# A change to a kernel

A Trainium2 kernel in Tile. Each change is traced through the code before it is run; then its result is given, and at the end why.

## The reference

~~~python
import math
import jax, jax.numpy as jnp
from jax import lax
import numpy as np
D_MODEL = 2048
BATCH = 1
SEQ = 1024
DEPTH = 1
N_MIXERS = 3
HEAD_DIM = 64
N_HEADS = D_MODEL // HEAD_DIM
BRANCH = N_HEADS * HEAD_DIM
N_KV_A = N_HEADS // 8
KV_A = N_KV_A * HEAD_DIM
WINDOW = 128
BLOCK = 128
NORM_EPS = 1e-6
NEG = -1e30
A_COLS = BRANCH + 2 * KV_A + BRANCH
B_COLS = 4 * BRANCH
C_COLS = 4 * BRANCH + N_HEADS
kernel_name = "hybrid_swa_stickbreak_fox_trunk"
def _n_layers_of(kind):
    return sum(1 for i in range(DEPTH) if i % N_MIXERS == kind)
def _alibi_slopes(n):
    return jnp.asarray(2.0 ** (-8.0 * np.arange(1, n + 1, dtype=np.float32) / n), dtype=jnp.float32)
def rmsnorm(x, g):
    xf = x.astype(jnp.float32)
    r = lax.rsqrt(jnp.mean(xf * xf, axis=-1, keepdims=True) + NORM_EPS)
    return (xf * r * g.astype(jnp.float32)).astype(x.dtype)
def swa_sink_mixer(h, w_in, sinks):
    B, S, _ = h.shape
    nb = S // BLOCK
    G = N_HEADS // N_KV_A
    q, k, v, z = jnp.split(h @ w_in, [BRANCH, BRANCH + KV_A, BRANCH + 2 * KV_A], axis=-1)
    q = q.reshape(B, nb, BLOCK, N_KV_A, G, HEAD_DIM).astype(jnp.float32)
    k = k.reshape(B, nb, BLOCK, N_KV_A, HEAD_DIM).astype(jnp.float32)
    v = v.reshape(B, nb, BLOCK, N_KV_A, HEAD_DIM).astype(jnp.float32)
    def band(a):
        prev = jnp.concatenate([jnp.zeros_like(a[:, :1]), a[:, :-1]], axis=1)
        return jnp.concatenate([prev, a], axis=2)
    kb, vb = band(k), band(v)
    scores = jnp.einsum('bnqhgd,bnkhd->bnhgqk', q, kb) * (HEAD_DIM ** -0.5)
    qi = jnp.arange(BLOCK)[:, None]
    kj = jnp.arange(2 * BLOCK)[None, :]
    dist = (qi + BLOCK - kj).astype(jnp.float32)
    s_pos = jnp.arange(nb)[:, None, None] * BLOCK - BLOCK + kj[None]
    valid = (dist >= 0) & (dist < WINDOW) & (s_pos >= 0)
    slopes = _alibi_slopes(N_HEADS).reshape(N_KV_A, G)
    scores = scores - slopes[:, :, None, None] * dist
    scores = jnp.where(valid[None, :, None, None], scores, NEG)
    sink = sinks.astype(jnp.float32).reshape(N_KV_A, G)
    sink_col = jnp.broadcast_to(sink[None, None, :, :, None, None], scores.shape[:-1] + (1,))
    p = jax.nn.softmax(jnp.concatenate([scores, sink_col], axis=-1), axis=-1)[..., :-1]
    o = jnp.einsum('bnhgqk,bnkhd->bnqhgd', p, vb).reshape(B, S, BRANCH)
    return o, z
def stick_breaking_mixer(h, w_in):
    B, S, _ = h.shape
    nb = S // BLOCK
    q, k, v, z = jnp.split(h @ w_in, 4, axis=-1)
    q = q.reshape(B, nb, BLOCK, N_HEADS, HEAD_DIM).transpose(1, 0, 3, 2, 4).astype(jnp.float32)
    k = k.reshape(B, S, N_HEADS, HEAD_DIM).astype(jnp.float32)
    v = v.reshape(B, S, N_HEADS, HEAD_DIM).astype(jnp.float32)
    s_pos = jnp.arange(S)
    scale = HEAD_DIM ** -0.5
    def block(args):
        qb, n = args
        t_pos = n * BLOCK + jnp.arange(BLOCK)
        logits = jnp.einsum('bhqd,bshd->bhqs', qb, k) * scale
        before = s_pos[None, :] < t_pos[:, None]
        log_fail = jnp.where(before, jax.nn.log_sigmoid(-logits), 0.0)
        incl = lax.cumsum(log_fail, axis=3, reverse=True)
        suffix = jnp.concatenate([incl[..., 1:], jnp.zeros_like(incl[..., :1])], axis=-1)
        a = jnp.where(before, jnp.exp(jax.nn.log_sigmoid(logits) + suffix), 0.0)
        return jnp.einsum('bhqs,bshd->bqhd', a, v)
    o = lax.map(block, (q, jnp.arange(nb)))
    o = o.transpose(1, 0, 2, 3, 4).reshape(B, S, BRANCH)
    return o, z
def forgetting_mixer(h, w_in, b_f):
    B, S, _ = h.shape
    nb = S // BLOCK
    q, k, v, z, f_logit = jnp.split(h @ w_in, [BRANCH, 2 * BRANCH, 3 * BRANCH, 4 * BRANCH], axis=-1)
    log_f = jax.nn.log_sigmoid(f_logit.astype(jnp.float32) + b_f.astype(jnp.float32))
    cum = lax.cumsum(log_f, axis=1).transpose(0, 2, 1)
    q = q.reshape(B, nb, BLOCK, N_HEADS, HEAD_DIM).transpose(1, 0, 3, 2, 4).astype(jnp.float32)
    cq = cum.reshape(B, N_HEADS, nb, BLOCK).transpose(2, 0, 1, 3)
    k = k.reshape(B, S, N_HEADS, HEAD_DIM).astype(jnp.float32)
    v = v.reshape(B, S, N_HEADS, HEAD_DIM).astype(jnp.float32)
    s_pos = jnp.arange(S)
    scale = HEAD_DIM ** -0.5
    def block(args):
        qb, cqb, n = args
        t_pos = n * BLOCK + jnp.arange(BLOCK)
        logits = jnp.einsum('bhqd,bshd->bhqs', qb, k) * scale + cqb[..., :, None] - cum[:, :, None, :]
        causal = s_pos[None, :] <= t_pos[:, None]
        p = jax.nn.softmax(jnp.where(causal, logits, NEG), axis=-1)
        return jnp.einsum('bhqs,bshd->bqhd', p, v)
    o = lax.map(block, (q, cq, jnp.arange(nb)))
    o = o.transpose(1, 0, 2, 3, 4).reshape(B, S, BRANCH)
    return o, z
def setup_inputs(seed: int = 0) -> dict:
    key = jax.random.key(seed)
    ks = jax.random.split(key, 12)
    n_a, n_b, n_c = _n_layers_of(0), _n_layers_of(1), _n_layers_of(2)
    f32 = jnp.float32
    nrm = jax.random.normal
    return {
        "x": nrm(ks[0], (BATCH, SEQ, D_MODEL), f32),
        "g_pre": 1.0 + 0.02 * nrm(ks[1], (DEPTH, D_MODEL), f32),
        "g_post": 1.0 + 0.02 * nrm(ks[2], (DEPTH, D_MODEL), f32),
        "w_in_a": nrm(ks[3], (n_a, D_MODEL, A_COLS), f32) * D_MODEL ** -0.5,
        "w_out_a": nrm(ks[4], (n_a, BRANCH, D_MODEL), f32) * BRANCH ** -0.5,
        "sinks_a": 0.5 * nrm(ks[5], (n_a, N_HEADS), f32),
        "w_in_b": nrm(ks[6], (n_b, D_MODEL, B_COLS), f32) * D_MODEL ** -0.5,
        "w_out_b": nrm(ks[7], (n_b, BRANCH, D_MODEL), f32) * BRANCH ** -0.5,
        "w_in_c": nrm(ks[8], (n_c, D_MODEL, C_COLS), f32) * D_MODEL ** -0.5,
        "b_f_c": 1.0 + 5.0 * jax.random.uniform(ks[9], (n_c, N_HEADS), f32),
        "w_out_c": nrm(ks[10], (n_c, BRANCH, D_MODEL), f32) * BRANCH ** -0.5,
    }
def reference(x, g_pre, g_post, w_in_a, w_out_a, sinks_a, w_in_b, w_out_b, w_in_c, b_f_c, w_out_c):
    for i in range(DEPTH):
        kind, j = i % N_MIXERS, i // N_MIXERS
        h = rmsnorm(x, g_pre[i])
        if kind == 0:
            o, z = swa_sink_mixer(h, w_in_a[j], sinks_a[j])
            w_out = w_out_a[j]
        elif kind == 1:
            o, z = stick_breaking_mixer(h, w_in_b[j])
            w_out = w_out_b[j]
        else:
            o, z = forgetting_mixer(h, w_in_c[j], b_f_c[j])
            w_out = w_out_c[j]
        y = (o.astype(z.dtype) * jax.nn.silu(z)) @ w_out
        x = x + rmsnorm(y, g_post[i])
    return x
_drawn_inputs = setup_inputs
def setup_inputs(seed=0):
    import zlib
    import numpy as np
    out = dict(_drawn_inputs(seed))
    spreads = {}
    factors = {}
    for name, (base, spread) in spreads.items():
        noise = np.random.default_rng([zlib.crc32(name.encode()), seed]).standard_normal(out[name].shape)
        drawn = base * np.exp(spread * noise) if base else spread * noise
        out[name] = __import__('jax').numpy.asarray(drawn.astype(out[name].dtype))
    for name, factor in factors.items():
        out[name] = (out[name] * factor).astype(out[name].dtype)
    return out
~~~

## The kernel

This version passes the check below. Parts that the changes do not touch are left out, as marked.

~~~python
from contextlib import ExitStack
import numpy as np
import concourse.bass as bass
import concourse.tile as tile
from concourse import mybir
from concourse.masks import make_identity
from concourse._compat import with_exitstack
F32 = mybir.dt.float32
F32R = mybir.dt.float32r
BF16 = mybir.dt.bfloat16
I32 = mybir.dt.int32
U32 = mybir.dt.uint32
# ... lines 13 to 15 left out
P = 128
D = 2048
SEQ = 1024
HALF = 512
NB = HALF // P
KC = D // P
NH = 32
HD = 64
NKV = 4
NPAIR = NH // 2
COL_K = D
COL_V = D + NKV * HD
COL_Z = D + 2 * NKV * HD
EPS = 1e-6
NEG8 = -8e30
SLOPES = [float(s) for s in 2.0 ** (-8.0 * np.arange(1, NH + 1, dtype=np.float32) / NH)]
RAW_BUFS = 4
SPLIT_BUFS = 3
# ... lines 34 to 39 stand in the diff
    tc: tile.TileContext,
    x: bass.AP,
    g_pre: bass.AP,
    g_post: bass.AP,
    w_in: bass.AP,
    w_out: bass.AP,
    sinks: bass.AP,
    out: bass.AP,
):
    nc = tc.nc
    xf = x.rearrange("b s d -> (b s) d")
    of = out.rearrange("b s d -> (b s) d")
    w1 = w_in.rearrange("o k c -> (o k) c")
    w2 = w_out.rearrange("o k c -> (o k) c")
    const = ctx.enter_context(tc.tile_pool(name="const", bufs=1))
    kvp = ctx.enter_context(tc.tile_pool(name="kvp", bufs=1))
    hp = ctx.enter_context(tc.tile_pool(name="hp", bufs=1))
    up = ctx.enter_context(tc.tile_pool(name="up", bufs=1))
    gp = ctx.enter_context(tc.tile_pool(name="gp", bufs=RAW_BUFS))
    sm = ctx.enter_context(tc.tile_pool(name="sm", bufs=4))
    dram = ctx.enter_context(tc.tile_pool(name="dram", bufs=1, space=bass.MemoryType.DRAM))
    ps = ctx.enter_context(tc.tile_pool(name="ps", bufs=2, space=bass.MemoryType.PSUM))
    grow = const.tile([KC, P], F32, name="grow")
    nc.sync.dma_start(grow, g_pre.rearrange("o (k p) -> (o k) p", p=P))
    ident = const.tile([P, P], F32, name="ident")
    make_identity(nc, ident)
    setup = tc.tile_pool(name="setup", bufs=1)
# ... lines 67 to 69 left out
    nc.gpsimd.affine_select(
        out=maskf, in_=maskf, pattern=[[1, P]], compare_op=ALU.is_gt, fill=0.0, base=0, channel_multiplier=-1
# ... lines 72 to 75 left out
    nc.gpsimd.iota(disti, pattern=[[-1, P]], base=0, channel_multiplier=1)
    distb = const.tile([P, P], F32, name="distb")
    nc.vector.tensor_copy(distb, disti)
    nc.vector.scalar_tensor_tensor(distb, maskf, float(P), distb, op0=ALU.mult, op1=ALU.add)
    nc.vector.tensor_scalar(distb, distb, -8.0, None, op0=ALU.mult)
    setup.__exit__(None, None, None)
    neg8 = const.tile([P, 1], F32, name="neg8")
    nc.vector.memset(neg8, NEG8)
    mhalf = const.tile([P, 1], F32, name="mhalf")
    nc.vector.memset(mhalf, -0.5)
    sink8 = const.tile([P, NH], F32, name="sink8")
    ssp = const.tile([P, 2, NB, 4], F32, name="ssp")
    r2 = const.tile([P, 2, NB], F32, name="r2")
    ssx = const.tile([P, NB, 4], F32, name="ssx")
    rcol = const.tile([P, NB], F32, name="rcol")
    rrow = const.tile([P, HALF], F32, name="rrow")
# ... lines 92 to 98 stand in the diff
        v = sm.tile([P, n], F32, tag="rs_v", name="rs_v")
        nc.vector.tensor_scalar(v, ss, 1.0 / D, rest, op0=ALU.mult, op1=ALU.add)
        r0 = sm.tile([P, n], F32, tag="rs_r", name="rs_r")
        nc.gpsimd.tensor_tensor(r0, v, mhalf.broadcast_to([P, n]) if n > 1 else mhalf, op=ALU.pow)
        w = sm.tile([P, n], F32, tag="rs_w", name="rs_w")
        nc.vector.scalar_tensor_tensor(w, r0, -0.5, r0, op0=ALU.mult, op1=ALU.mult)
        nc.vector.tensor_tensor(w, w, v, op=ALU.mult)
        nc.vector.scalar_tensor_tensor(dst, w, 1.5, r0, op0=ALU.add, op1=ALU.mult)
    def src_in(col, g):
        return w1[g * 512 : (g + 1) * 512, col : col + P].rearrange("(k p) c -> p k c", p=P)
    def src_v(g):
        return w1[g * 256 : (g + 1) * 256, COL_V : COL_V + 256].rearrange("(k p) c -> p k c", p=P)
    def src_out(c, k):
        return w2[k * P : (k + 1) * P, c * 512 : (c + 1) * 512]
    stream = []
    for g in range(8):
        stream.append((src_v(g), 2, "v0"))
    for half in range(2):
        if half:
            for g in range(8):
                stream.append((src_v(g), 2, "v"))
        for t in range(2):
            for g in range(4):
                stream.append((src_in(COL_K + t * P, g), 4, "k"))
        for p in range(NPAIR):
            for col in (p * P, COL_Z + p * P):
                for g in range(4):
                    stream.append((src_in(col, g), 4, "in"))
        for c in range(3 if half else 4):
            for k in range(KC):
                stream.append((src_out(c, k), 1, "out"))
# ... lines 130 to 136 stand in the diff
        while state["dma"] < min(limit, len(stream)):
            i = state["dma"]
            src, nk, _ = stream[i]
            raw = gp.tile([P, 512], F32, tag="raw", name="raw")
            nc.sync.dma_start(raw.rearrange("p (k c) -> p k c", k=nk) if nk > 1 else raw, src)
            raws[i] = raw
            state["dma"] += 1
    def pump_split(limit):
        while state["split"] < min(limit, len(stream)):
            i = state["split"]
            pump_dma(i + 1)
            raw = raws.pop(i)
            kind = stream[i][2]
            if isinstance(kind, int):
                hi, lo = wl[0][:, kind, :], wl[1][:, kind, :]
            else:
                hi = gp.tile([P, 512], F32R, tag="g_hi", name="g_hi", bufs=SPLIT_BUFS)
                lo = gp.tile([P, 512], F32R, tag="g_lo", name="g_lo", bufs=SPLIT_BUFS)
            nc.scalar.copy(hi, raw)
            nc.vector.tensor_tensor(lo, raw, hi.bitcast(F32), op=ALU.subtract)
            splits[i] = (hi, lo)
            state["split"] += 1
    def next_granule(look_split=LOOK_SPLIT, look_dma=LOOK_DMA):
        while isinstance(stream[state["use"]][2], int):
            state["use"] += 1
        i = state["use"]
        state["use"] += 1
        pump_split(i + 1 + look_split)
        pump_dma(i + 1 + look_dma)
        return splits.pop(i)
# ... lines 167 to 173 stand in the diff
        nc.scalar.activation(h[0][:, k, :], pt, AF.Copy, scale=gcol[:, k : k + 1])
        nc.vector.scalar_tensor_tensor(
            h[1][:, k, :], pt, gcol[:, k : k + 1], h[0][:, k, :].bitcast(F32), op0=ALU.mult, op1=ALU.subtract
        )
    def x_square(xs, c, junks, pin=lambda i: i):
        for b in range(NB):
            acc = ssx[:, b, c : c + 1]
            if b < 2:
                pin(nc.scalar.activation(junks[0], xs[:, b, :], AF.Square, accum_out=acc))
            else:
                pin(
                    nc.vector.tensor_tensor_reduce(
                        out=junks[1], in0=xs[:, b, :], in1=xs[:, b, :], scale=1.0, scalar=0.0,
                        op0=ALU.mult, op1=ALU.add, accum_out=acc,
                    )
                )
    def x_scales():
        ms = sm.tile([P, NB], F32, tag="ms", name="ms")
# ... lines 192 to 198 stand in the diff
    def broadcast_row(dst, row):
# ... lines 200 to 211 stand in the diff
        pk3 = k32.rearrange("p (b j) -> p b j", j=P)
        for i in range(2):
            kv = 2 * t + i
            src = pk3[i * HD : (i + 1) * HD]
            o = (1 - i) * HD
            a = i * HD
            kh = k_hi[a : a + HD, kv, 1:5, :]
            nc.scalar.copy(kh, src)
            nc.vector.tensor_copy(k_hi[o : o + HD, kv, 1:5, :], kh.bitcast(F32))
            nc.vector.tensor_tensor(k_lo[a : a + HD, kv, 1:5, :], src, kh.bitcast(F32), op=ALU.subtract)
            nc.vector.tensor_copy(k_lo[o : o + HD, kv, 1:5, :], k_lo[a : a + HD, kv, 1:5, :].bitcast(F32))
    def passes(gr, h):
        return ((gr[0], h[0]), (gr[1], h[0]), (gr[0], h[1]))
    def in_slot(acc, h, g, fresh, done):
        gr = next_granule()
        for i in range(4):
            k = g * 4 + i
            for j, (w, hh) in enumerate(passes(gr, h)):
                nc.tensor.matmul(
                    acc,
                    lhsT=w[:, i * P : (i + 1) * P],
                    rhs=hh[:, k, :],
# ... lines 234 to 245 stand in the diff
                else:
                    nc.tensor.matmul(
                        s_ps[:, hh, :],
                        lhsT=q,
                        rhs=kt[:, kv, b : b + 2, :].rearrange("p b j -> p (b j)"),
                        start=j == 0,
                        stop=j == 1,
                    )
        m3 = mask.unsqueeze(1).broadcast_to([P, 2, P])
        if first:
# ... lines 256 to 262 stand in the diff
            h = 2 * p + hh
# ... lines 264 to 270 stand in the diff
                op1=ALU.max,
                accum_out=m[:, hh : hh + 1],
            )
        nm = sm.tile([P, 2], F32, tag="nm", name="nm")
        nc.vector.tensor_scalar(nm, m, -0.125, None, op0=ALU.mult)
        den = sm.tile([P, 2], F32, tag="den", name="den")
        for hh in range(2):
            nc.scalar.activation(
                t[:, hh, :], t[:, hh, :], AF.Exp, bias=nm[:, hh : hh + 1], scale=0.125, accum_out=den[:, hh : hh + 1]
            )
        rec = sm.tile([P, 2], F32, tag="rec", name="rec")
# ... lines 282 to 396 stand in the diff
    def y_scale(half, b):
        ss = sm.tile([P, 1], F32, tag="ss", name="ss")
        nc.vector.tensor_reduce(ss, ssp[:, half, b, :], axis=AX.X, op=ALU.add)
        rsqrt(r2[:, half, b : b + 1], ss)
    def finalize(pool, b, c):
        rows, cols = slice(b * P, (b + 1) * P), slice(c * 512, (c + 1) * 512)
        yt = pool.tile([P, 512], F32, tag="xt1", name="fin_y", bufs=4)
        xt = pool.tile([P, 512], F32, tag="xt1", name="fin_x", bufs=4)
        nc.sync.dma_start(yt, y_dram[rows, cols])
        nc.sync.dma_start(xt, xf[rows, cols])
        def finish():
            nc.vector.scalar_tensor_tensor(yt, yt, r2[:, 0, b : b + 1], xt, op0=ALU.mult, op1=ALU.add)
# ... lines 409 to 415 stand in the diff
            for j, (w, hh) in enumerate(passes(gr, h)):
                nc.tensor.matmul(
                    pvs[b // 2][:, b % 2, :],
                    lhsT=hh[:, k, b * P : (b + 1) * P],
                    rhs=w[:, i * 256 : (i + 1) * 256],
                    start=k == 0 and j == 0 and b % 2 == 0,
                    stop=k == KC - 1 and j == 2,
                    skip_group_check=True,
                )
# ... lines 425 to 440 stand in the diff
        nc.vector.tensor_copy(gcol, gps)
        x_cols(2, 4)
        pump_dma(2)
        x_cols(4, 6)
        pump_split(1)
        pump_dma(3)
        pvs = v_accs()
        def x_piece(k):
            x_transpose(xall[:, :, k * P : (k + 1) * P], k, h0)
        x_piece(0)
        x_piece(1)
        x_cols(6, 8)
        nc.sync.dma_start(sink8, sinks.broadcast_to([P, NH]))
        nc.gpsimd.tensor_scalar(sink8, sink8, 8.0, None, op0=ALU.mult)
        for k in range(KC):
            if k % 2 == 0:
                gr = next_granule(1, 3)
                if k + 8 < KC:
                    x_cols(k + 8, k + 10)
            v_slot(pvs, h0, k, gr)
            if k + 2 < KC:
                x_piece(k + 2)
            if k == KC - 3:
                for c in range(3):
                    x_square(xall[:, :, c * 512 : (c + 1) * 512], c, junks, tc.keep_in_program_order)
            if k == KC - 1:
                x_square(xall[:, :, 3 * 512 :], 3, junks, tc.keep_in_program_order)
        x_scales()
        for b in range(NB):
# ... lines 470 to 491 stand in the diff
        hp.tile([P, KC, HALF], F32R, tag="hl", name="h_lo1"),
    )
    with tc.tile_pool(name="out0", bufs=1) as op:
        junks = [op.tile([P, 512], BF16, name=f"junk1{i}") for i in range(2)]
        xts = {}
        def prep_load(c):
            xts[c] = op.tile([P, NB, 512], F32, tag="xt", name="xt", bufs=1)
            nc.sync.dma_start(xts[c], x_src(1, c * 512, (c + 1) * 512))
        def chunk_load(k):
            xb = op.tile([P, HALF], F32, tag="xb", name="xb", bufs=2)
            for a in range(4):
                d0 = k * P + 32 * a
                nc.sync.dma_start(
                    xb[32 * a : 32 * a + 32, :].rearrange("j (c i) -> j c i", i=32),
                    xf[HALF:SEQ, d0 : d0 + 32].rearrange("(c j) i -> j c i", j=32),
                )
            xts["b", k] = xb
        def chunk_split(k):
            xt = op.tile([P, HALF], F32, tag="xtr", name="xtr", bufs=1)
            nc.vector.transpose(xt, xts.pop(("b", k)))
            nc.scalar.activation(h1[0][:, k, :], xt, AF.Copy, scale=gcol[:, k : k + 1])
            nc.vector.scalar_tensor_tensor(
# ... lines 514 to 533 stand in the diff
                y_evac(accs[b], 0, b, c, yg, gpo, junks[0])
                nc.sync.dma_start(y_dram[b * P : (b + 1) * P, c * 512 : (c + 1) * 512], yg)
    assert not events, sorted(events)
    pvs = v_accs()
    for k in range(KC):
        if k % 2 == 0:
            gr = next_granule()
        v_slot(pvs, h1, k, gr)
# ... lines 542 to 560 stand in the diff
    wl += (
        hp.tile([P, KC, 512], F32R, tag="hh", name="wl_hi"),
        hp.tile([P, KC, 512], F32R, tag="hl", name="wl_lo"),
    )
    with tc.tile_pool(name="out1", bufs=1) as op:
# ... lines 566 to 587 stand in the diff
        pump_split(len(stream))
        assert not events, sorted(events)
        gpo = op.tile([P, 512], F32, tag="gpo", name="gpo1", bufs=2)
        broadcast_row(gpo, g_post[:, 3 * 512 : 4 * 512])
        part = op.tile([P, NB], F32, name="part")
        nc.vector.tensor_reduce(part, ssp[:, 1, :, 0:3], axis=AX.X, op=ALU.add)
# ... lines 594 to 609 stand in the diff
                    )
            nc.scalar.activation(junk, acc, AF.Square, accum_out=ssp[:, 1, b, 3:4])
            rsqrt(r2[:, 1, b : b + 1], ssp[:, 1, b, 3:4], part[:, b : b + 1])
            nc.vector.tensor_tensor(yts[b][:, 3 * 512 :], acc, gpo, op=ALU.mult)
            for c in range(4):
                sl = slice(c * 512, (c + 1) * 512)
                nc.vector.scalar_tensor_tensor(
                    yts[b][:, sl], yts[b][:, sl], r2[:, 1, b : b + 1], xt[c], op0=ALU.mult, op1=ALU.add
                )
                nc.sync.dma_start(of[blk * P : (blk + 1) * P, sl], yts[b][:, sl])
_INS = ["x", "g_pre", "g_post", "w_in_a", "w_out_a", "sinks_a"]
def kernel(**inputs):
    import concourse.bacc as bacc
    from concourse.bass_utils import run_bass_kernel_spmd
    nc = bacc.Bacc("TRN2", target_bir_lowering=False, num_devices=1)
# ... lines 625 to 629 left out
    args.append(nc.dram_tensor("out_0", (1, SEQ, D), F32, kind="ExternalOutput").ap())
# ... lines 631 to 634 left out
~~~

## The check

Each version is built for the chip and then run in the instruction-level simulator with its race detector on. The run must end, and the outputs must be finite and agree with the reference within bounds. A version can fail by a data race, a semaphore race, a deadlock, NaN or inf, wrong values, a read of memory that it has not written, or a refusal by the build. The simulator fills memory that was never written with NaN and refuses most reads of bytes that still belong to an earlier tile. Tile gives a tile its slot at its first write; tiles of one tag take their slots in the order in which the code first writes them, while other ready work may be reordered; a deadlock over slots is found when the kernel is built.

## Change 1, to the kernel above

~~~diff
--- before.py
+++ after.py
@@ -34,6 +34,8 @@
 LOOK_SPLIT = 2
 LOOK_DMA = 5
 WARM = 10
+F_BUFS = 1
+SPILL = 12
 @with_exitstack
 def tile_swa_layer(
     ctx: ExitStack,
@@ -92,7 +94,9 @@
     gcol = const.tile([P, KC], F32, name="gcol")
     k_hi = kvp.tile([P, NKV, 5, P], F32R, tag="kh", name="k_hi")
     k_lo = kvp.tile([P, NKV, 5, P], F32R, tag="kl", name="k_lo")
-    v_hl = kvp.tile([P, 5, NKV, P], F32R, tag="v", name="v_hl")
+    v_x = kvp.tile([P, 6, NKV, P], F32R, tag="v", name="v_x")
+    nc.gpsimd.memset(v_x[0:HD, 0, :, :].bitcast(F32), 0.0)
+    nc.gpsimd.memset(v_x[HD:P, 1, :, :].bitcast(F32), 0.0)
     y_dram = dram.tile([HALF, D], F32, name="y_dram")
     def rsqrt(dst, ss, rest=EPS):
         n = dst.shape[1]
@@ -130,7 +134,7 @@
                 if half and c and k % 2:
                     kl = 8 * (c - 1) + k // 2
                     stream.append((src_out(3, kl), 1, kl))
-    state = {"dma": 0, "split": 0, "use": 0}
+    state = {"dma": 0, "split": 0, "use": 0, "part": 0, "take": 0}
     raws, splits = {}, {}
     wl = []
     def pump_dma(limit):
@@ -167,7 +171,7 @@
     def x_src(half, c0, c1):
         return xf[half * HALF : (half + 1) * HALF, c0:c1].rearrange("(b p) c -> p b c", p=P)
     def x_transpose(xs, k, h):
-        pt = ps.tile([P, NB, P], F32, tag="pt", name="pt_x")
+        pt = ps.tile([P, NB, P], F32, tag="pt" if k % 2 else "o", name="pt_x", bufs=1)
         for b in range(NB):
             nc.tensor.transpose(pt[:, b, :], xs[:, b, :], ident)
         pt = pt.rearrange("p b t -> p (b t)")
@@ -192,7 +196,7 @@
         nc.vector.tensor_reduce(ms, ssx, axis=AX.X, op=ALU.add)
         rsqrt(rcol, ms)
     def x_row():
-        pt = ps.tile([P, NB, P], F32, tag="pt", name="pt_r")
+        pt = ps.tile([P, NB, P], F32, tag="pt", name="pt_r", bufs=1)
         for b in range(NB):
             nc.tensor.transpose(pt[:, b, :], rcol[:, b : b + 1].broadcast_to([P, P]), ident)
         nc.scalar.copy(rrow, pt.rearrange("p b t -> p (b t)"))
@@ -200,12 +204,21 @@
         nc.sync.dma_start(dst, row.broadcast_to([P, dst.shape[1]]))
     def v_evac(pv, b):
         src = pv.rearrange("p (k d) -> p k d", d=HD)
-        r = rcol[:, b : b + 1]
-        vh = v_hl[:, b + 1, :, 0:HD]
-        nc.scalar.activation(vh, src, AF.Copy, scale=r)
-        nc.vector.scalar_tensor_tensor(
-            v_hl[:, b + 1, :, HD:P], src, r, vh.bitcast(F32), op0=ALU.mult, op1=ALU.subtract
-        )
+        for lo, idx in ((0, b + 1), (HD, b + 2)):
+            rows = slice(lo, lo + HD)
+            r = rcol[rows, b : b + 1]
+            vh = v_x[rows, idx, :, 0:HD]
+            nc.scalar.activation(vh, src[rows], AF.Copy, scale=r)
+            nc.vector.scalar_tensor_tensor(
+                v_x[rows, idx, :, HD:P], src[rows], r, vh.bitcast(F32), op0=ALU.mult, op1=ALU.subtract
+            )
+    def v_twice(pool, kv):
+        y = pool.tile([P, 2, NB, P], F32R, tag="vy", name="v_y", bufs=1)
+        for i, rows, idx in ((0, slice(0, HD), 0), (1, slice(HD, P), 2)):
+            src = v_x[rows, idx : idx + NB, kv, :].bitcast(F32)
+            nc.gpsimd.tensor_copy(y[0:HD, i], src)
+            nc.gpsimd.tensor_copy(y[HD:P, i], src)
+        return y
     def k_evac(pk, t):
         k32 = gp.tile([P, 512], F32, tag="tmp", name="k32", bufs=1)
         nc.vector.tensor_tensor(k32, pk, rrow, op=ALU.mult)
@@ -234,12 +247,13 @@
                     start=fresh and i == 0 and j == 0,
                     stop=done and i == 3 and j == 2,
                 )
-    def att_scores(a, half, p, b):
+    def att_scores(a, half, e, b):
+        p = a["p0"] + e
         kv = p // 4
         first = half == 0 and b == 0
-        s_ps = ps.tile([P, 2, 2 * P], F32, tag="s", name="s_ps")
+        s_ps = ps.tile([P, 2, 2 * P], F32, tag="s", name="s_ps", bufs=2)
         for hh in range(2):
-            q = a["q"][hh][:, b * P : (b + 1) * P]
+            q = a["q", e][hh][:, b * P : (b + 1) * P]
             for j, kt in enumerate((k_hi, k_lo)):
                 if first:
                     nc.tensor.matmul(s_ps[:, hh, P:], lhsT=q, rhs=kt[:, kv, 1, :], start=j == 0, stop=j == 1)
@@ -256,7 +270,7 @@
             nc.vector.copy_predicated(s_ps[:, :, P:], m3, neg8.unsqueeze(2).broadcast_to([P, 2, P]))
         else:
             nc.vector.copy_predicated(s_ps[:, :, P:], m3, s_ps[:, :, 0:P])
-        t = a["pool"].tile([P, 2, P + 1], F32, tag="t", name="t", bufs=3)
+        t = a["pool"].tile([P, 2, P + 1], F32, tag="t", name="t", bufs=4)
         nc.gpsimd.tensor_copy(t[:, :, P : P + 1], sink8[:, 2 * p : 2 * p + 2].unsqueeze(2))
         m = sm.tile([P, 2], F32, tag="m", name="m")
         for hh in range(2):
@@ -264,7 +278,7 @@
             nc.vector.tensor_tensor_reduce(
                 out=t[:, hh, 0:P],
                 in0=s_ps[:, hh, P:],
-                in1=a["bias"][:, hh, :],
+                in1=a["bias", e][:, hh, :],
                 scale=1.0,
                 scalar=sink8[:, h : h + 1],
                 op0=ALU.add,
@@ -282,115 +296,144 @@
         nc.vector.reciprocal(rec, den)
         for hh in range(2):
             nc.vector.tensor_scalar(t[:, hh, 0:P], t[:, hh, 0:P], rec[:, hh : hh + 1], 0.5, op0=ALU.mult, op1=ALU.mult)
-        a["t"][b] = t
-    def att_transpose(a, half, p, b):
-        first = half == 0 and b == 0
-        t = a["t"].pop(b)
-        pt = ps.tile([P, 2, P], F32, tag="pt", name="pt_p")
-        for hh in range(2):
-            nc.tensor.transpose(pt[:, hh, :], t[:, hh, 0:P], ident)
+        a["t", e, b] = t
+    def att_transpose(a, half, b):
         pool = a["pool"]
-        ph = pool.tile([P, 2, P], F32R, tag="ph", name="ph", bufs=2)
-        pl = pool.tile([P, 2, P], F32R, tag="pl", name="pl", bufs=2)
-        phc = pool.tile([P, 2, P], F32R, tag="phc", name="phc", bufs=2)
-        plc = pool.tile([P, 2, P], F32R, tag="plc", name="plc", bufs=2)
-        nc.scalar.copy(ph, pt)
-        nc.vector.tensor_tensor(pl, pt, ph.bitcast(F32), op=ALU.subtract)
-        for src, dst in ((ph, phc), (pl, plc)):
+        pt = ps.tile([P, 2, 4, HD], F32, tag="pt", name="pt_p", bufs=1)
+        for e in range(2):
+            t = a.pop(("t", e, b))
+            for hh in range(2):
+                nc.tensor.transpose(pt[:, :, 2 * e + hh, :], t[:, hh, 0:P], ident)
+        f = pool.tile([P, 2, 2, 4, HD], F32R, tag="f", name="f", bufs=F_BUFS)
+        g = pool.tile([P, 2, 4, HD], F32R, tag="g", name="g", bufs=F_BUFS)
+        nc.scalar.copy(f[:, 0], pt)
+        nc.vector.tensor_tensor(f[:, 1], pt, f[:, 0].bitcast(F32), op=ALU.subtract)
+        low, high = slice(0, HD), slice(HD, P)
+        for sec, rows, keep in ((0, low, False), (1, high, True)):
+            for hl, dst in ((0, rows), (1, high if sec == 0 else low)):
+                nc.gpsimd.affine_select(
+                    out=g[dst, sec], in_=f[rows, hl, sec].bitcast(F32),
+                    pattern=[[0, 4], [1 if keep else -1, HD]],
+                    compare_op=ALU.is_ge if keep else ALU.is_gt,
+                    fill=0.0, base=0, channel_multiplier=-1 if keep else 1,
+                )
             nc.gpsimd.affine_select(
-                out=dst, in_=src.bitcast(F32), pattern=[[0, 2], [1, P]], compare_op=ALU.is_ge,
-                fill=0.0, base=0, channel_multiplier=-1,
-            )
-            if not first:
-                nc.gpsimd.affine_select(
-                    out=src, in_=src.bitcast(F32), pattern=[[0, 2], [-1, P]], compare_op=ALU.is_gt,
-                    fill=0.0, base=0, channel_multiplier=1,
-                )
-        a["p"][b] = (ph, pl, phc, plc)
-    def att_values(a, half, p, b):
-        kv = p // 4
-        first = half == 0 and b == 0
-        ph, pl, phc, plc = a["p"].pop(b)
-        o_ps = ps.tile([P, 2, P], F32, tag="o", name="o_ps")
-        todo = [(phc, b + 1), (plc, b + 1)]
-        if not first:
-            todo += [(ph, b), (pl, b)]
-        for i, (pp, slot) in enumerate(todo):
+                out=f[rows, :, sec], in_=f[rows, :, sec].bitcast(F32),
+                pattern=[[0, 2], [0, 4], [-1 if keep else 1, HD]],
+                compare_op=ALU.is_gt if keep else ALU.is_ge,
+                fill=0.0, base=0, channel_multiplier=1 if keep else -1,
+            )
+        a["f", b] = (f, g)
+    def att_values(a, half, b):
+        p0 = a["p0"]
+        kv = p0 // 4
+        pool = a["pool"]
+        f, g = a.pop(("f", b))
+        y = a["y"]
+        o_ps = ps.tile([P, 4, 2, HD], F32, tag="o", name="o_ps", bufs=1)
+        flat = o_ps.rearrange("p a h i -> p (a h i)")
+        for hl in range(2):
             nc.tensor.matmul(
-                o_ps.rearrange("p h q -> p (h q)"),
-                lhsT=v_hl[:, slot, kv, :],
-                rhs=pp.rearrange("p h q -> p (h q)"),
-                start=i == 0,
-                stop=i == len(todo) - 1,
-            )
-        oc = a["pool"].tile([P, P], F32, tag="oc", name="oc", bufs=2)
-        nc.scalar.copy(oc[0:HD, :], o_ps[HD:P, 0, :])
-        nc.scalar.copy(oc[HD:P, :], o_ps[0:HD, 1, :])
-        s = a["s"]
+                flat, lhsT=v_x[:, b + 1, kv, :], rhs=f[:, hl].rearrange("p s h i -> p (s h i)"),
+                start=hl == 0, stop=False, skip_group_check=True,
+            )
+        for sec in range(2):
+            nc.tensor.matmul(
+                flat[:, sec * 256 : (sec + 1) * 256], lhsT=y[:, sec, b, :],
+                rhs=g[:, sec].rearrange("p h i -> p (h i)"), start=False, stop=True, skip_group_check=True,
+            )
+        oc = pool.tile([P, 4, HD], F32, tag="oc", name="oc", bufs=1)
+        s = pool.tile([P, 2, 2, HD], F32, tag="sb", name="s_o", bufs=2)
+        s4 = s.rearrange("p s e i -> p (s e) i")
+        nc.scalar.copy(oc[0:HD], o_ps[HD:P, :, 0, :])
+        nc.scalar.copy(oc[HD:P], o_ps[0:HD, :, 1, :])
+        nc.vector.tensor_tensor(s4[0:HD], o_ps[0:HD, :, 0, :], oc[0:HD], op=ALU.add)
+        nc.vector.tensor_tensor(s4[HD:P], o_ps[HD:P, :, 1, :], oc[HD:P], op=ALU.add)
         sl = slice(b * P, (b + 1) * P)
-        nc.vector.tensor_tensor(s[0:HD, sl], o_ps[0:HD, 0, :], oc[0:HD, :], op=ALU.add)
-        nc.vector.tensor_tensor(s[HD:P, sl], o_ps[HD:P, 1, :], oc[HD:P, :], op=ALU.add)
-        if b == NB - 1:
-            u_hi, u_lo = a["u"]
-            nc.vector.tensor_tensor(s, s, a["z"], op=ALU.mult)
-            nc.scalar.copy(u_hi[:, p, :], s)
-            nc.vector.tensor_tensor(u_lo[:, p, :], s, u_hi[:, p, :].bitcast(F32), op=ALU.subtract)
+        for e in range(2):
+            nc.vector.tensor_tensor(
+                a["u"][:, p0 + e, sl].rearrange("p (s i) -> p s i", i=HD),
+                s[:, :, e, :],
+                a["z", e][:, sl].rearrange("p (s i) -> p s i", i=HD),
+                op=ALU.mult,
+            )
     events = {}
     def at(slot, fn):
         events.setdefault(slot, []).append(fn)
     def run_events(slot):
         for fn in events.pop(slot, []):
             fn()
-    def in_phase(half, h, u, pool, base):
-        for p in range(NPAIR):
-            a = {"pool": pool, "t": {}, "p": {}, "u": u}
-            s0 = base + 8 * p
-            acc = ps.tile([P, HALF], F32, tag="acc", name="acc_q")
-            for g in range(4):
-                in_slot(acc, h, g, g == 0, g == 3)
-                if g == 3:
-                    qa = pool.tile([P, HALF], F32R, tag="qa", name="qa", bufs=1)
-                    qb = pool.tile([P, HALF], F32R, tag="qb", name="qb", bufs=1)
-                    q32 = gp.tile([P, HALF], F32, tag="tmp", name="q32", bufs=1)
-                    nc.vector.tensor_tensor(q32, acc, rrow, op=ALU.mult)
-                    nc.scalar.copy(qa[0:HD, :], q32[0:HD, :])
-                    nc.scalar.copy(qb[HD:P, :], q32[HD:P, :])
-                    nc.vector.tensor_tensor(qa[HD:P, :], q32[0:HD, :], qa[0:HD, :].bitcast(F32), op=ALU.subtract)
-                    nc.vector.tensor_tensor(qb[0:HD, :], q32[HD:P, :], qb[HD:P, :].bitcast(F32), op=ALU.subtract)
-                    a["q"] = (qa, qb)
-                    bias = pool.tile([P, 2, P], F32, tag="bias", name="bias", bufs=2)
-                    for hh in range(2):
-                        nc.vector.tensor_scalar(bias[:, hh, :], distb, SLOPES[2 * p + hh], None, op0=ALU.mult)
-                    a["bias"] = bias
-                run_events(s0 + g)
-            a["s"] = pool.tile([P, HALF], F32, tag="sbuf", name="s_o", bufs=1)
+    def q_evac(a, e, acc):
+        pool, p = a["pool"], a["p0"] + e
+        qa = pool.tile([P, HALF], F32R, tag="qa", name="qa", bufs=2)
+        qb = pool.tile([P, HALF], F32R, tag="qb", name="qb", bufs=2)
+        q32 = gp.tile([P, HALF], F32, tag="tmp", name="q32", bufs=1)
+        nc.vector.tensor_tensor(q32, acc, rrow, op=ALU.mult)
+        nc.scalar.copy(qa[0:HD, :], q32[0:HD, :])
+        nc.scalar.copy(qb[HD:P, :], q32[HD:P, :])
+        nc.vector.tensor_tensor(qa[HD:P, :], q32[0:HD, :], qa[0:HD, :].bitcast(F32), op=ALU.subtract)
+        nc.vector.tensor_tensor(qb[0:HD, :], q32[HD:P, :], qb[HD:P, :].bitcast(F32), op=ALU.subtract)
+        a["q", e] = (qa, qb)
+        bias = pool.tile([P, 2, P], F32, tag="bias", name="bias", bufs=2)
+        for hh in range(2):
+            nc.vector.tensor_scalar(bias[:, hh, :], distb, SLOPES[2 * p + hh], None, op0=ALU.mult)
+        a["bias", e] = bias
+    def z_evac(a, e, acc):
+        z = a["pool"].tile([P, HALF], F32, tag="z", name="z", bufs=2)
+        th = gp.tile([P, HALF], F32, tag="tmp", name="th", bufs=1)
+        nc.vector.tensor_tensor(z, acc, rrow, op=ALU.mult)
+        nc.scalar.activation(th, z, AF.Tanh, scale=0.5)
+        nc.vector.scalar_tensor_tensor(z, th, 1.0, z, op0=ALU.add, op1=ALU.mult)
+        a["z", e] = z
+    def in_phase(half, h, u, pool):
+        y = None
+        for i in range(NPAIR // 2):
+            s0 = 16 * i
+            a = {"pool": pool, "p0": 2 * i, "u": u}
+            if i % 2 == 0:
+                y = {}
+                at(s0 + 12, lambda y=y, kv=i // 2: y.update(t=v_twice(pool, kv)))
             for b in range(NB):
-                at(s0 + 7 + b, lambda a=a, p=p, b=b: att_transpose(a, half, p, b))
-                at(s0 + 9 + b, lambda a=a, p=p, b=b: att_values(a, half, p, b))
-                at(s0 + 4 + b, lambda a=a, p=p, b=b: att_scores(a, half, p, b))
-            acc = ps.tile([P, HALF], F32, tag="acc", name="acc_z")
-            for g in range(4):
-                in_slot(acc, h, g, g == 0, g == 3)
-                if g == 3:
-                    z = pool.tile([P, HALF], F32, tag="z", name="z", bufs=1)
-                    th = gp.tile([P, HALF], F32, tag="tmp", name="th", bufs=1)
-                    nc.vector.tensor_tensor(z, acc, rrow, op=ALU.mult)
-                    nc.scalar.activation(th, z, AF.Tanh, scale=0.5)
-                    nc.vector.scalar_tensor_tensor(z, th, 1.0, z, op0=ALU.add, op1=ALU.mult)
-                    a["z"] = z
-                run_events(s0 + 4 + g)
-    def out_slot(accs, u, k, fresh, done):
+                at(s0 + 11 + 4 * b, lambda a=a, b=b: att_transpose(a, half, b))
+                at(s0 + 15 + 4 * b, lambda a=a, b=b, y=y: (a.update(y=y["t"]), att_values(a, half, b)))
+                for e in range(2):
+                    at(s0 + 6 + 2 * e + 4 * b, lambda a=a, e=e, b=b: att_scores(a, half, e, b))
+            for j, evac in enumerate((q_evac, q_evac, z_evac, z_evac)):
+                acc = ps.tile([P, HALF], F32, tag="acc", name="acc_i", bufs=4)
+                for g in range(4):
+                    in_slot(acc, h, g, g == 0, g == 3)
+                    if g == 3:
+                        evac(a, j % 2, acc)
+                    run_events(s0 + 4 * j + g)
+    parts, pieces = [], {}
+    def pump_parts(limit):
+        while state["part"] < min(limit, len(parts)):
+            i = state["part"]
+            src, cols = parts[i]()
+            hi = gp.tile([P, 512], F32R, tag="u_hi", name="u_hi", bufs=SPLIT_BUFS)
+            lo = gp.tile([P, 512], F32R, tag="u_lo", name="u_lo", bufs=SPLIT_BUFS)
+            hi_v, lo_v = (x.rearrange("p (k t) -> p k t", t=cols) if cols < 512 else x for x in (hi, lo))
+            nc.scalar.copy(hi_v, src)
+            nc.vector.tensor_tensor(lo_v, src, hi_v.bitcast(F32), op=ALU.subtract)
+            pieces[i] = (hi, lo)
+            state["part"] += 1
+    def next_part():
+        i = state["take"]
+        state["take"] += 1
+        pump_parts(i + 1 + LOOK_SPLIT)
+        return pieces.pop(i)
+    def out_slot(accs, k, fresh, done):
         gr = next_granule()
+        u = next_part()
         for b in range(NB):
             for j, (w, uu) in enumerate(passes(gr, u)):
                 nc.tensor.matmul(
                     accs[b],
-                    lhsT=uu[:, k, b * P : (b + 1) * P],
+                    lhsT=uu[:, b * P : (b + 1) * P],
                     rhs=w,
                     start=fresh and j == 0,
                     stop=done and j == 2,
                 )
-    ACC_TAGS = [("acc", "s", "acc", "s"), ("o", "o", "acc", "s"), ("acc", "s", "o", "o"), ("acc", "s", "acc", "s")]
     def y_evac(acc, half, b, c, yg, gpost, junk):
         nc.scalar.activation(junk, acc, AF.Square, accum_out=ssp[:, half, b, c : c + 1])
         nc.vector.tensor_tensor(yg, acc, gpost, op=ALU.mult)
@@ -409,7 +452,7 @@
             nc.sync.dma_start(of[rows, cols], yt)
         return finish
     def v_accs():
-        return [ps.tile([P, 2, 256], F32, tag="o", name="acc_v") for _ in range(2)]
+        return [ps.tile([P, 2, 256], F32, tag="acc", name="acc_v", bufs=4) for _ in range(2)]
     def v_slot(pvs, h, k, gr):
         i = k % 2
         for b in range(NB):
@@ -425,16 +468,16 @@
     h_hi = hp.tile([P, KC, HALF], F32R, tag="hh", name="h_hi0")
     h_lo = hp.tile([P, KC, HALF], F32R, tag="hl", name="h_lo0")
     h0 = (h_hi, h_lo)
-    xall = up.tile([P, NB, D], F32, tag="uh", name="xall")
+    xall = up.tile([P, NB, D], F32, tag="u", name="xall")
     def x_cols(k0, k1):
         nc.sync.dma_start(xall[:, :, k0 * P : k1 * P], x_src(0, k0 * P, k1 * P))
     with tc.tile_pool(name="pro", bufs=1) as pro:
         junks = [pro.tile([P, 512], BF16, name=f"junk{i}") for i in range(2)]
-        gps = ps.tile([P, KC], F32, tag="s", name="gps")
+        gps = ps.tile([P, KC], F32, tag="s", name="gps", bufs=2)
         x_cols(0, 1)
         pump_dma(1)
         x_cols(1, 2)
-        warm = ps.tile([P, NB, P], F32, tag="pt", name="warm")
+        warm = ps.tile([P, NB, P], F32, tag="pt", name="warm", bufs=1)
         for i in range(WARM):
             nc.tensor.transpose(warm[:, i % NB, :], ident, ident)
         nc.tensor.transpose(gps, grow, ident[:KC, :KC])
@@ -470,22 +513,25 @@
             v_evac(pvs[b // 2][:, b % 2, :], b)
     def k_phase(h):
         for t in range(2):
-            acc = ps.tile([P, HALF], F32, tag="acc", name="acc_k")
+            acc = ps.tile([P, HALF], F32, tag="acc", name="acc_k", bufs=4)
             for g in range(4):
                 in_slot(acc, h, g, g == 0, g == 3)
                 if t == 0 and g == 0:
                     x_row()
             k_evac(acc, t)
     k_phase(h0)
-    u_hi = up.tile([P, KC, HALF], F32R, tag="uh", name="u_hi0")
-    u_lo = up.tile([P, KC, HALF], F32R, tag="ul", name="u_lo0")
-    u0 = (u_hi, u_lo)
-    SPILL = 6
+    def new_u(n):
+        u = up.tile([P, KC, HALF], F32, tag="u", name=f"u{n}")
+        return u
+    def out_accs():
+        return [ps.tile([P, 512], F32, tag="acc", name="acc_o", bufs=4) for _ in range(NB)]
+    u0 = new_u(0)
+    parts += [lambda k=k: (u0[:, k, :], 512) for c in range(4) for k in range(KC)]
     with tc.tile_pool(name="att0", bufs=1) as att:
-        in_phase(0, h0, u0, att, 0)
-        accs = [ps.tile([P, 512], F32, tag=ACC_TAGS[0][b], name="acc_o") for b in range(NB)]
+        in_phase(0, h0, u0, att)
+        accs = out_accs()
         for k in range(SPILL):
-            out_slot(accs, u0, k, k == 0, False)
+            out_slot(accs, k, k == 0, False)
             run_events(128 + k)
     h1 = (
         hp.tile([P, KC, HALF], F32R, tag="hh", name="h_hi1"),
@@ -514,20 +560,20 @@
                 h1[1][:, k, :], xt, gcol[:, k : k + 1], h1[0][:, k, :].bitcast(F32), op0=ALU.mult, op1=ALU.subtract
             )
         for c in range(4):
-            s0 = 134 + 13 * c
+            s0 = 140 + 12 * c
             at(s0, lambda c=c: prep_load(c))
             at(s0 + 5, lambda c=c: x_square(xts[c], c, junks))
         for k in range(KC):
-            at(135 + 3 * k, lambda k=k: chunk_load(k))
-            at(139 + 3 * k, lambda k=k: chunk_split(k))
-        at(188, x_scales)
+            at(140 + 3 * k, lambda k=k: chunk_load(k))
+            at(144 + 3 * k, lambda k=k: chunk_split(k))
+        at(190, x_scales)
         for c in range(4):
             if c:
-                accs = [ps.tile([P, 512], F32, tag=ACC_TAGS[c][b], name="acc_o") for b in range(NB)]
+                accs = out_accs()
             gpo = op.tile([P, 512], F32, tag="gpo", name="gpo", bufs=1)
             broadcast_row(gpo, g_post[:, c * 512 : (c + 1) * 512])
             for k in range(SPILL if c == 0 else 0, KC):
-                out_slot(accs, u0, k, k == 0, k == KC - 1)
+                out_slot(accs, k, k == 0, k == KC - 1)
                 run_events(128 + 16 * c + k)
             for b in range(NB):
                 yg = op.tile([P, 512], F32, tag="yg", name="yg", bufs=2)
@@ -542,19 +588,19 @@
         if k == 3:
             nc.gpsimd.tensor_copy(k_hi[:, :, 0, :], k_hi[:, :, 4, :].bitcast(F32))
             nc.gpsimd.tensor_copy(k_lo[:, :, 0, :], k_lo[:, :, 4, :].bitcast(F32))
-            nc.gpsimd.tensor_copy(v_hl[:, 0, :, :], v_hl[:, 4, :, :].bitcast(F32))
+            nc.gpsimd.tensor_copy(v_x[0:HD, 0, :, :], v_x[0:HD, 4, :, :].bitcast(F32))
+            nc.gpsimd.tensor_copy(v_x[HD:P, 1, :, :], v_x[HD:P, 5, :, :].bitcast(F32))
     for b in range(NB):
         v_evac(pvs[b // 2][:, b % 2, :], b)
     k_phase(h1)
-    u1 = (
-        up.tile([P, KC, HALF], F32R, tag="uh", name="u_hi1"),
-        up.tile([P, KC, HALF], F32R, tag="ul", name="u_lo1"),
-    )
+    u1 = new_u(1)
+    parts += [lambda k=k: (u1[:, k, :], 512) for c in range(3) for k in range(KC)]
+    parts += [lambda b=b, j=j: (u1[:, 4 * j : 4 * j + 4, b * P : (b + 1) * P], P) for b in range(NB) for j in range(4)]
     with tc.tile_pool(name="att1", bufs=1) as att:
-        in_phase(1, h1, u1, att, 0)
-        accs = [ps.tile([P, 512], F32, tag=ACC_TAGS[0][b], name="acc_o") for b in range(NB)]
+        in_phase(1, h1, u1, att)
+        accs = out_accs()
         for k in range(SPILL):
-            out_slot(accs, u1, k, k == 0, False)
+            out_slot(accs, k, k == 0, False)
             run_events(128 + k)
     assert not events, sorted(events)
     yts = [kvp.tile([P, D], F32, tag=t, name="y1") for t in ("kh", "kl", "v")]
@@ -566,22 +612,22 @@
         junk = op.tile([P, 512], BF16, name="junk2")
         yts.append(op.tile([P, D], F32, name="y13"))
         for b in range(NB):
-            at(136, lambda b=b: y_scale(0, b))
+            at(141, lambda b=b: y_scale(0, b))
         fins = {}
         def fin_start(b, c):
             fins[(b, c)] = finalize(op, b, c)
         for b in range(NB):
             for c in range(4):
-                s0 = 138 + 2 * (4 * b + c)
+                s0 = 142 + 2 * (4 * b + c)
                 at(s0, lambda b=b, c=c: fin_start(b, c))
                 at(s0 + 3, lambda b=b, c=c: fins.pop((b, c))())
         for c in range(3):
             if c:
-                accs = [ps.tile([P, 512], F32, tag=ACC_TAGS[c][b], name="acc_o") for b in range(NB)]
+                accs = out_accs()
             gpo = op.tile([P, 512], F32, tag="gpo", name="gpo1", bufs=2)
             broadcast_row(gpo, g_post[:, c * 512 : (c + 1) * 512])
             for k in range(SPILL if c == 0 else 0, KC):
-                out_slot(accs, u1, k, k == 0, k == KC - 1)
+                out_slot(accs, k, k == 0, k == KC - 1)
                 run_events(128 + 16 * c + k)
             for b in range(NB):
                 y_evac(accs[b], 1, b, c, yts[b][:, c * 512 : (c + 1) * 512], gpo, junk)
@@ -594,16 +640,19 @@
         nc.vector.tensor_scalar(part, part, 1.0 / D, EPS, op0=ALU.mult, op1=ALU.add)
         for b in range(NB):
             blk = NB + b
-            acc = ps.tile([P, 512], F32, tag="acc", name="acc_l")
+            acc = ps.tile([P, 512], F32, tag="acc", name="acc_l", bufs=4)
             xt = []
             for c in range(4):
                 xt.append(op.tile([P, 512], F32, tag="xt1", name="xt1", bufs=4))
                 nc.sync.dma_start(xt[c], xf[blk * P : (blk + 1) * P, c * 512 : (c + 1) * 512])
             for k in range(KC):
-                for j, (w, uu) in enumerate(passes(wl, u1)):
+                i = k % 4
+                if i == 0:
+                    u = next_part()
+                for j, (w, uu) in enumerate(passes(wl, u)):
                     nc.tensor.matmul(
                         acc,
-                        lhsT=uu[:, k, b * P : (b + 1) * P],
+                        lhsT=uu[:, i * P : (i + 1) * P],
                         rhs=w[:, k, :],
                         start=k == 0 and j == 0,
                         stop=k == KC - 1 and j == 2,
~~~

### Trace

1. Hunks in order.
- Constants: `F_BUFS = 1` and `SPILL = 12` are added.
- `v_hl` (5 slots) becomes `v_x` (6 slots), with two memsets. `state` gains `part` and `take`.
- `x_transpose` alternates PSUM tags `pt` and `o`, bufs=1. `x_row` uses `pt`, bufs=1.
- `v_evac` writes the two row halves at different indices. `v_twice` is new.
- `att_scores` takes `e`, and `t` gets bufs=4. `att_transpose` and `att_values` are rewritten over two head pairs with `f`, `g`, `y`.
- `in_phase` now handles two pairs per trip of 16 slots, with `q_evac` and `z_evac`.
- `u` is one F32 tile, split on the fly through `parts` and tags `u_hi`/`u_lo`.
- Accumulators all use tag `acc`, bufs=4. Event slots move to 140 and later in half 0's output phase, and to 141 and later in half 1's. The last loop uses `next_part`.

2. PSUM banks: `pt` 1, `o` 1, `s` 2, `acc` 4, which is 8. `pt_p` is 2·4·64·4 = 2048 bytes, `o_ps` is 2048 and `s_ps` is 2048. Each fits the 2 KiB bank that the Trainium skill's PSUM page gives.

3. SBUF during attention: kvp 10240+10240+12288 = 32768; hp 65536; up 32768; gp 8192 + 12288 + 12288 + 2048 = 34816. The att pool holds t about 4.2K, f 4096, g 2048, oc 1024, sb 2048, qa/qb 8192, bias 2048, z 4096 and vy 4096, about 31.9K. The sum is near 197.8K, plus about 6K for const and sm. Roughly 208 KiB (212992 bytes) is usable, so more than 5 KiB stays free.

4. Is `v_x` indexed rightly? Block b's low keys sit at index b+1 and its high keys at b+2. So `v_x[:, b + 1]` holds low keys of block b and high keys of block b-1. For query section 0, the low rows keep j<=i (current) and all high rows are previous. For section 1, all low rows are current, and the high rows keep j>i (previous). The selects on `f` do exactly this, if the channel index counts from the operand's start. `g` takes the complement, and `y` takes low indices 0..3 (previous low) and high indices 2..5 (current high). The algebra matches. For half 0, b=0, the previous slots are low index 0 and high index 1, both memset; `v_x[0:HD,5]` and `v_x[HD:P,0]` are never read.

5. Layout of `o_ps`: `f` flattens as s, h=2e+hh, i, so a = 2s+e and the next axis is hh. `s4` uses (s e). Rows 0..63 take hh=0 and rows 64..127 take hh=1. The first matmul has start over all 512 columns, and the section matmuls then accumulate on set bits. This agrees.

6. Event slots for trip i: scores at 6+2e+4b (6..20), transposes at 11+4b, values at 15+4b (to 27), `v_twice` at 12. At slot 15 values(0) is registered before transpose(1), so `f` with one buffer is free in time. `vy` is rewritten at odd trip +28, after values at +27. The last trip (i=7) ends at 112+27 = 139 = 128+11, inside `SPILL = 12`.

7. Does `z` with bufs=2 jam? At slot 27 the next trip's `z_evac` for e=0 precedes values(i,3) in code, and that reads the old z. Its write waits for that reader. The reader needs `o`, `oc`, `sb`, `f` and `y`, none of which depends on the new z, so ready work can pass it. No cycle appears.

8. Parts: at spill k=11 the pump limit is 14, so pieces 0..13 are read. Pair 13 finished at 96+27 = 123. Piece 14 is pumped at k=12, after slot 139 ran. Counts are 64 in half 0 and 48+16 in half 1, matching the takes. Three pieces live at once fit `SPLIT_BUFS`.

9. Output-phase events: half 0 reaches 190 of 191, and half 1 reaches 142+30+3 = 175 = 128+47. All are consumed.

10. Which weights does each new projection read? The new loop is `for j, evac in enumerate((q_evac, q_evac, z_evac, z_evac))`, each with four `in_slot` calls, so the wanted order is q(2i), q(2i+1), z(2i), z(2i+1). The granules come from `next_granule`, which returns `splits.pop(i)` for the running `state["use"]`; `in_slot` passes no column. The stream is built by
`for p in range(NPAIR):` / `for col in (p * P, COL_Z + p * P):` / four granules.
That order is q0, z0, q1, z1. Does any hunk touch it? The hunks go from old line 92 to old line 130 with a constant shift of 4, so these printed lines stand.

11. By hand, trip i=0: j=0 takes granules of columns 0..127, pair 0's q, correct. j=1 takes `COL_Z + 0`, pair 0's gate, and `q_evac(a, 1, acc)` stores it as pair 1's query. j=2 takes columns 128..255, pair 1's q, and `z_evac(a, 0, acc)` makes it pair 0's gate. j=3 takes `COL_Z + 128`, pair 1's gate, correct. Middle trip i=3: j=1 gets z6 for q7, and j=2 gets q7 for z6. Last trip i=7: z14 serves as q15 and q15 as z14. Granule counts and shapes match (16 per trip), so nothing stops or starves.

12. Effect: every even pair has the wrong gate and every odd pair the wrong query, in both halves. All values stay finite, since the softmax still subtracts its maximum. `y` is then largely wrong in every row, and the post norm rescales it to order one.

13. Remaining build risks: `transpose` into the strided `pt[:, :, 2 * e + hh, :]`, the memset through `bitcast(F32)` of bytes later used as F32R weights, and Pool copies between partition halves. The Trainium skill does not say that any of these is refused. They are possible faults only; the swapped weight order is certain on every schedule. The forecast is finite but wrong outputs.

Verdict before the run: it gives wrong values (chance of passing: 3 in 100).

### Result

The version gave wrong values.

~~~text
output 0 (1, 1024, 2048): relative error 8.362e-01 (under 2e-2 is asked for); farthest at (0, 584, 1121): -2.3867712020874023 for 4.056981086730957
~~~

## Trying a fix

Steps 10 to 12 found it: the stream still alternates q and z columns per pair, while `in_phase` takes q, q, z, z. The finite relative error 8.362e-01, farthest at (0, 584, 1121), agrees. The repair must queue both q columns before both z columns.

~~~diff
--- before.py
+++ after.py
@@ -125,6 +125,6 @@
             for g in range(4):
                 stream.append((src_in(COL_K + t * P, g), 4, "k"))
-        for p in range(NPAIR):
-            for col in (p * P, COL_Z + p * P):
+        for p in range(0, NPAIR, 2):
+            for col in (p * P, (p + 1) * P, COL_Z + p * P, COL_Z + (p + 1) * P):
                 for g in range(4):
                     stream.append((src_in(col, g), 4, "in"))
~~~

Each trip now receives q(2i), q(2i+1), z(2i), z(2i+1), the order of its four evacuations. Eight trips of 16 granules keep the count at 128 per half, so later granules, slots and SBUF use are unchanged. The run reached a comparison, so build and memory already held. The remaining risk is a value fault in the new mask, `g` or `y` layout that the swap hid; recounting those sections shows none. Chance of passing: 93 in 100.

The patched version passed the check.

The patched version passed, so the one reordering cures the fault in both halves, since both are built by the same loop. It gives up nothing of the change and adds no ordering. The printed code shows no other place to mend: the `src_v`, `src_out` and key granules are still taken in the order queued. The pass is one simulated schedule; the patched version was not run on a chip.

## Why change 1 failed

The rule is that a queue without a key hands out items by position: `next_granule()` pops by `state["use"]`, and `in_slot` names no column, so producer and consumer must list the same order. Before the change `in_phase` took q and then z of a single pair, just as the stream was built. The wrong weights were in the program itself, so a chip would compute the same wrong result (not run).

The trace in hindsight. The forecast was right. Steps 10 and 11 decided it by setting the untouched stream order against the new consumer order. Recounted: 16 granules a trip, spill slot 139, 64 parts per half, the last output events at 190 and 175, and an attention pool of 31872 bytes (31776 before `t` is padded to a multiple of 32 bytes) all hold.

Step 5 relied on an order: "the section matmuls then accumulate on set bits" needs the `start=True` matmul to be issued first. The patched version passed with those lines unchanged, so nothing in the runs counts against the step. Step 7's slot doubt and step 13's build doubts were settled by the first run, which built and ran to its end, and the masks and layouts of steps 4 and 5 by the pass.

To carry over. When a loop is regrouped but draws its operands from a prebuilt queue that carries no key, write out the producer's order beside the consumer's for one trip. Equal counts and shapes prove nothing about which item arrives.
